# AdaLN modulation matmuls rebuilt around a VectorE block transpose, with a reordered startup pipeline and a new split of the final output tile

A Trainium2 kernel in Tile, reviewed for correctness before it was run.

## The reference

~~~python
import jax, jax.numpy as jnp
from jax import lax
import numpy as np
D_MODEL = 1024
BATCH = 1
SEQ = 512
DEPTH = 1
DEC_BATCH = 8
DEC_SEQ = 4
PAST_LEN = 1024
PAGE_SIZE = 128
EPS = 1e-6
GLA_HEADS = 4
GLA_DK = D_MODEL // 2 // GLA_HEADS
GLA_DV = D_MODEL // GLA_HEADS
GLA_RANK = 16
GLA_TAU = 16.0
GLA_CHUNK = 64
GLA_SCALE = GLA_DK ** -0.5
DSW_GROUPS = ((128, 1), (512, 4), (2048, 16))
DSW_N_GROUPS = len(DSW_GROUPS)
DSW_HEADS = 4
DSW_HEAD_DIM = 64
DSW_SCALE = DSW_HEAD_DIM ** -0.5
BAND_BLOCK = 128
ROPE_THETA = 10000.0
D_FF = -(-8 * D_MODEL // (3 * 256)) * 256
GLA_QK_W = GLA_HEADS * GLA_DK
GLA_V_W = GLA_HEADS * GLA_DV
DSW_W = DSW_N_GROUPS * DSW_HEADS * DSW_HEAD_DIM
DSW_OUT_W = DSW_HEADS * DSW_HEAD_DIM
IN_SIZES = (GLA_QK_W, GLA_QK_W, GLA_V_W, GLA_V_W, GLA_RANK, DSW_W, DSW_W, DSW_W, D_MODEL, D_MODEL)
IN_W = sum(IN_SIZES)
IN_OFFSETS = tuple(int(o) for o in np.cumsum(IN_SIZES)[:-1])
kernel_name = "gla_dilated_window_hybrid_adaln_step"
def _rmsnorm(x, g):
    xf = x.astype(jnp.float32)
    y = xf * lax.rsqrt(jnp.mean(xf * xf, axis=-1, keepdims=True) + EPS)
    return (y * g.astype(jnp.float32)).astype(x.dtype)
def _rope(x, pos):
    half = x.shape[-1] // 2
    inv = ROPE_THETA ** (-jnp.arange(half, dtype=jnp.float32) / half)
    ang = pos[:, None] * inv[None, :]
    cos, sin = jnp.cos(ang)[:, None, :], jnp.sin(ang)[:, None, :]
    xf = x.astype(jnp.float32)
    x1, x2 = xf[..., :half], xf[..., half:]
    return jnp.concatenate([x1 * cos - x2 * sin, x2 * cos + x1 * sin], axis=-1).astype(x.dtype)
def _masked_softmax(s, valid):
    s = jnp.where(valid, s, -jnp.inf)
    m = jnp.max(s, axis=-1, keepdims=True)
    e = jnp.exp(s - m)
    den = jnp.sum(e, axis=-1, keepdims=True)
    return e / den, (m + jnp.log(den))[..., 0]
def _gla(q, k, v, log_a, S0):
    B, T, H, dk = q.shape
    dv = v.shape[-1]
    C = min(GLA_CHUNK, T)
    n = T // C
    f = lambda a: a.astype(jnp.float32).reshape(B, n, C, H, a.shape[-1]).transpose(0, 1, 3, 2, 4)
    qc, kc, vc, lc = f(q) * GLA_SCALE, f(k), f(v), f(log_a)
    b = jnp.cumsum(lc, axis=3)
    b_last = b[:, :, :, -1:, :]
    qg = qc * jnp.exp(b)
    kd = kc * jnp.exp(-b)
    kl = kc * jnp.exp(b_last - b)
    causal = jnp.tril(jnp.ones((C, C), jnp.float32))
    att = jnp.einsum('bnhcd,bnhsd->bnhcs', qg, kd) * causal
    intra = jnp.einsum('bnhcs,bnhsv->bnhcv', att, vc)
    dec = jnp.exp(b_last[:, :, :, 0, :])
    def step(S, inp):
        qg_c, kl_c, v_c, dec_c = inp
        inter = jnp.einsum('bhcd,bhdv->bhcv', qg_c, S)
        S = dec_c[..., None] * S + jnp.einsum('bhcd,bhcv->bhdv', kl_c, v_c)
        return S, inter
    xs = (jnp.moveaxis(qg, 1, 0), jnp.moveaxis(kl, 1, 0), jnp.moveaxis(vc, 1, 0), jnp.moveaxis(dec, 1, 0))
    S_fin, inter = lax.scan(step, S0.astype(jnp.float32), xs)
    o = intra + jnp.moveaxis(inter, 0, 1)
    o = o.transpose(0, 1, 3, 2, 4).reshape(B, T, H, dv)
    return o, S_fin
def _band_attn(q, k, v, max_dist):
    N, L, H, hd = q.shape
    blk = BAND_BLOCK
    nb = -(-L // blk)
    pad = nb * blk - L
    blocks = lambda a: jnp.pad(a, ((0, 0), (0, pad), (0, 0), (0, 0))).reshape(N, nb, blk, H, hd)
    qb, kb, vb = blocks(q), blocks(k), blocks(v)
    def with_prev(a):
        prev = jnp.concatenate([jnp.zeros_like(a[:, :1]), a[:, :-1]], axis=1)
        return jnp.concatenate([prev, a], axis=2)
    kw, vw = with_prev(kb), with_prev(vb)
    s = jnp.einsum('nbqhd,nbkhd->nbhqk', qb, kw).astype(jnp.float32) * DSW_SCALE
    qi = jnp.arange(blk)[:, None] + blk
    ki = jnp.arange(2 * blk)[None, :]
    dist = qi - ki
    kabs = jnp.arange(nb)[:, None, None] * blk - blk + ki[None]
    valid = (dist >= 0) & (dist <= max_dist) & (kabs >= 0)
    p, lse = _masked_softmax(s, valid[None, :, None])
    o = jnp.einsum('nbhqk,nbkhd->nbqhd', p.astype(v.dtype), vw).reshape(N, nb * blk, H, hd)[:, :L]
    lse = lse.transpose(0, 1, 3, 2).reshape(N, nb * blk, H)[:, :L]
    return o, lse
def _dilated_band(q, k, v, dil, n_keys):
    B, T, H, hd = q.shape
    L = T // dil
    fold = lambda a: a.reshape(B, L, dil, H, hd).transpose(0, 2, 1, 3, 4).reshape(B * dil, L, H, hd)
    o, lse = _band_attn(fold(q), fold(k), fold(v), n_keys)
    o = o.reshape(B, dil, L, H, hd).transpose(0, 2, 1, 3, 4).reshape(B, T, H, hd)
    lse = lse.reshape(B, dil, L, H).transpose(0, 2, 1, 3).reshape(B, T, H)
    return o, lse
def _combine(outs, lses):
    w = jax.nn.softmax(jnp.stack(lses, axis=0), axis=0)[..., None]
    return jnp.sum(w * jnp.stack(outs, axis=0).astype(jnp.float32), axis=0)
def _dsw_prompt(q, k, v):
    T = q.shape[1]
    outs, lses, new = [], [], []
    for g, (win, dil) in enumerate(DSW_GROUPS):
        o, lse = _dilated_band(q[:, :, g], k[:, :, g], v[:, :, g], dil, win // dil)
        outs.append(o)
        lses.append(lse)
        keep = min(win, T)
        new.append(jnp.stack([k[:, T - keep:, g], v[:, T - keep:, g]], axis=2))
    return _combine(outs, lses), tuple(new)
def _dsw_sample(q, k, v, caches):
    S = q.shape[1]
    outs, lses, new = [], [], []
    for g, (win, dil) in enumerate(DSW_GROUPS):
        cache = caches[g]
        Wb = cache.shape[1]
        kc = jnp.concatenate([cache[:, :, 0].astype(k.dtype), k[:, :, g]], axis=1)
        vc = jnp.concatenate([cache[:, :, 1].astype(v.dtype), v[:, :, g]], axis=1)
        n_keys = win // dil
        idx = Wb + jnp.arange(S)[:, None] - jnp.arange(n_keys + 1)[None, :] * dil
        valid = idx >= 0
        idxc = jnp.maximum(idx, 0)
        kg, vg = kc[:, idxc], vc[:, idxc]
        s = jnp.einsum('bshd,bskhd->bhsk', q[:, :, g], kg).astype(jnp.float32) * DSW_SCALE
        p, lse = _masked_softmax(s, valid[None, None])
        outs.append(jnp.einsum('bhsk,bskhd->bshd', p.astype(vg.dtype), vg))
        lses.append(lse.transpose(0, 2, 1))
        keep = min(win, Wb + S)
        new.append(jnp.stack([kc[:, Wb + S - keep:], vc[:, Wb + S - keep:]], axis=2))
    return _combine(outs, lses), tuple(new)
def _layer(x, c, pos, S0, caches, norm1_g, norm2_g, w_ada, b_ada, w_in, b_in, w_alpha2, b_alpha2,
           gla_norm_g, w_proj_a, w_proj_b, w_out, w_up, w_down):
    B, T, D = x.shape
    mod = (jax.nn.silu(c) @ w_ada + b_ada).reshape(B, 6, 1, D)
    sh1, sc1, g1, sh2, sc2, g2 = (mod[:, i] for i in range(6))
    h = _rmsnorm(x, norm1_g) * (1 + sc1) + sh1
    proj = h @ w_in + b_in
    gq, gk, gv, gr, glr, dq, dk, dv, ga, gb = jnp.split(proj, IN_OFFSETS, axis=-1)
    heads = lambda a, n: a.reshape(B, T, GLA_HEADS, n)
    log_a = jax.nn.log_sigmoid((glr @ w_alpha2 + b_alpha2).astype(jnp.float32)) / GLA_TAU
    o_a, S_new = _gla(heads(gq, GLA_DK), heads(gk, GLA_DK), heads(gv, GLA_DV), heads(log_a, GLA_DK), S0)
    o_a = (_rmsnorm(o_a, gla_norm_g).reshape(B, T, GLA_V_W) * jax.nn.silu(gr.astype(jnp.float32))).astype(x.dtype)
    dsw = lambda a: a.reshape(B, T, DSW_N_GROUPS * DSW_HEADS, DSW_HEAD_DIM)
    q = _rope(dsw(dq), pos).reshape(B, T, DSW_N_GROUPS, DSW_HEADS, DSW_HEAD_DIM)
    k = _rope(dsw(dk), pos).reshape(B, T, DSW_N_GROUPS, DSW_HEADS, DSW_HEAD_DIM)
    v = dv.reshape(B, T, DSW_N_GROUPS, DSW_HEADS, DSW_HEAD_DIM)
    if caches is None:
        o_b, new_kv = _dsw_prompt(q, k, v)
    else:
        o_b, new_kv = _dsw_sample(q, k, v, caches)
    o_b = o_b.reshape(B, T, DSW_OUT_W).astype(x.dtype)
    merged = jax.nn.sigmoid(ga) * (o_a @ w_proj_a) + jax.nn.sigmoid(gb) * (o_b @ w_proj_b)
    x = x + g1 * (merged @ w_out)
    h2 = _rmsnorm(x, norm2_g) * (1 + sc2) + sh2
    u1, u2 = jnp.split(h2 @ w_up, 2, axis=-1)
    x = x + g2 * ((jax.nn.silu(u1) * u2) @ w_down)
    return x, S_new, new_kv
def setup_inputs(seed: int = 0) -> dict:
    key = jax.random.key(seed)
    ks = jax.random.split(key, 24)
    nrm = lambda k, shape, scale: jax.random.normal(k, shape, jnp.float32) * scale
    D = D_MODEL
    kv_shape = lambda win: (DEPTH, DEC_BATCH, min(win, PAST_LEN), 2, DSW_HEADS, DSW_HEAD_DIM)
    return {
        "x_prompt": nrm(ks[0], (BATCH, SEQ, D), 1.0),
        "x_sample": nrm(ks[1], (DEC_BATCH, DEC_SEQ, D), 1.0),
        "state_gla": nrm(ks[2], (DEPTH, DEC_BATCH, GLA_HEADS, GLA_DK, GLA_DV), 1.0),
        "cache_kv_w128": nrm(ks[3], kv_shape(DSW_GROUPS[0][0]), 1.0),
        "cache_kv_w512": nrm(ks[4], kv_shape(DSW_GROUPS[1][0]), 1.0),
        "cache_kv_w2048": nrm(ks[5], kv_shape(DSW_GROUPS[2][0]), 1.0),
        "c_prompt": nrm(ks[6], (BATCH, D), 1.0),
        "c_sample": nrm(ks[7], (DEC_BATCH, D), 1.0),
        "norm1_g": 1.0 + nrm(ks[8], (DEPTH, D), 0.05),
        "norm2_g": 1.0 + nrm(ks[9], (DEPTH, D), 0.05),
        "w_ada": nrm(ks[10], (DEPTH, D, 6 * D), 0.5 * D ** -0.5),
        "b_ada": nrm(ks[11], (DEPTH, 6 * D), 0.02),
        "w_in": nrm(ks[12], (DEPTH, D, IN_W), D ** -0.5),
        "b_in": nrm(ks[13], (DEPTH, IN_W), 0.02),
        "w_alpha2": nrm(ks[14], (DEPTH, GLA_RANK, GLA_QK_W), GLA_RANK ** -0.5),
        "b_alpha2": nrm(ks[15], (DEPTH, GLA_QK_W), 0.1),
        "gla_norm_g": 1.0 + nrm(ks[16], (DEPTH, GLA_DV), 0.05),
        "w_proj_a": nrm(ks[17], (DEPTH, GLA_V_W, D), GLA_V_W ** -0.5),
        "w_proj_b": nrm(ks[18], (DEPTH, DSW_OUT_W, D), DSW_OUT_W ** -0.5),
        "w_out": nrm(ks[19], (DEPTH, D, D), D ** -0.5),
        "w_up": nrm(ks[20], (DEPTH, D, 2 * D_FF), D ** -0.5),
        "w_down": nrm(ks[21], (DEPTH, D_FF, D), D_FF ** -0.5),
        "normf_g": 1.0 + nrm(ks[22], (D,), 0.05),
    }
def reference(x_prompt, x_sample, state_gla, cache_kv_w128, cache_kv_w512, cache_kv_w2048, c_prompt, c_sample,
              norm1_g, norm2_g, w_ada, b_ada, w_in, b_in, w_alpha2, b_alpha2, gla_norm_g, w_proj_a, w_proj_b,
              w_out, w_up, w_down, normf_g):
    pos_p = jnp.arange(x_prompt.shape[1], dtype=jnp.float32)
    pos_s = PAST_LEN + jnp.arange(x_sample.shape[1], dtype=jnp.float32)
    S0_p = jnp.zeros((x_prompt.shape[0], GLA_HEADS, GLA_DK, GLA_DV), jnp.float32)
    xp, xs = x_prompt, x_sample
    sp_list, kvp_list, ss_list, kvs_list = [], [], [], []
    for l in range(DEPTH):
        lw = (norm1_g[l], norm2_g[l], w_ada[l], b_ada[l], w_in[l], b_in[l], w_alpha2[l], b_alpha2[l],
              gla_norm_g[l], w_proj_a[l], w_proj_b[l], w_out[l], w_up[l], w_down[l])
        xp, s_p, kv_p = _layer(xp, c_prompt, pos_p, S0_p, None, *lw)
        xs, s_s, kv_s = _layer(xs, c_sample, pos_s, state_gla[l],
                               (cache_kv_w128[l], cache_kv_w512[l], cache_kv_w2048[l]), *lw)
        sp_list.append(s_p)
        kvp_list.append(kv_p)
        ss_list.append(s_s)
        kvs_list.append(kv_s)
    y_prompt = _rmsnorm(xp, normf_g)
    y_sample = _rmsnorm(xs, normf_g)
    state_gla_p = jnp.stack(sp_list).astype(x_prompt.dtype)
    kv128_p = jnp.stack([kv[0] for kv in kvp_list])
    kv512_p = jnp.stack([kv[1] for kv in kvp_list])
    kv2048_p = jnp.stack([kv[2] for kv in kvp_list])
    state_gla_s = jnp.stack(ss_list).astype(state_gla.dtype)
    kv128_s = jnp.stack([kv[0] for kv in kvs_list])
    kv512_s = jnp.stack([kv[1] for kv in kvs_list])
    kv2048_s = jnp.stack([kv[2] for kv in kvs_list])
    return (y_prompt, y_sample, state_gla_p, kv128_p, kv512_p, kv2048_p, state_gla_s, kv128_s, kv512_s, kv2048_s)
_drawn_inputs = setup_inputs
def setup_inputs(seed=0):
    import zlib
    import numpy as np
    out = dict(_drawn_inputs(seed))
    spreads = {}
    factors = {'norm2_g': 4.054, 'gla_norm_g': 8.0}
    for name, (base, spread) in spreads.items():
        noise = np.random.default_rng([zlib.crc32(name.encode()), seed]).standard_normal(out[name].shape)
        drawn = base * np.exp(spread * noise) if base else spread * noise
        out[name] = __import__('jax').numpy.asarray(drawn.astype(out[name].dtype))
    for name, factor in factors.items():
        out[name] = (out[name] * factor).astype(out[name].dtype)
    return out
~~~

## The kernel before

This version passed the check below.

Parts that the change does not touch are left out, as marked.

~~~python
from contextlib import ExitStack
import numpy as np
import concourse.bass as bass
from concourse import mybir
F32 = mybir.dt.float32
F32R = mybir.dt.float32r
AF = mybir.ActivationFunctionType
ALU = mybir.AluOpType
AX = mybir.AxisListType
PSUM = bass.MemoryType.PSUM
D = 1024
NP = 512
NB = 8
NS = 4
T = NP + NB * NS
NH = T // 2
KD = D // 128
DFF = 2816
KF = DFF // 128
PAST = 1024
EPS = 1e-6
OFF = dict(gq=0, gk=512, gv=1024, gr=2048, glr=3072, dq=3088, dk=3856, dv=4624, ga=5392, gb=6416)
NEG = -1.0e30
FT = {}
for _n, _c in (("gk", 4), ("gq", 4), ("dk", 6), ("dq", 6), ("gr", 8), ("ga", 8), ("gb", 8)):
    for _i in range(_c):
        FT[(_n, _i)] = len(FT)
NFT = len(FT)
CA = {}
_o = 0
for _n, _w in (("cP", 256), ("sel", 9), ("ident", 128), ("n1g", 8), ("n2g", 8), ("nfg", 8), ("bada", 48),
               ("bft", NFT), ("glrb", 1), ("ba2", 4), ("glag", 2), ("sel32", 32), ("rsel", 4), ("gms", 32),
               ("dm", 4), ("ms0", 132), ("mb", 8), ("negi", 2)):
    CA[_n] = (_o, _o + _w)
    _o += _w
NA = _o
CB = ["cos", "sin", "wal4", "glrw", "bvs", "glam", "m12", "pm0", "pm1", "bvg0", "bvg1", "bvd0", "bvd1"]
NRAW = 2112
GB_ORDER = [("gb", m) for m in range(6)] + [("pb", 0), ("pb", 1), ("gb", 6), ("pb", 2), ("pb", 3), ("gb", 7)]
GB_ORDER += [("pb", m) for m in range(4, 8)]
def up_order():
    seq = []
    for m in range(KF):
        seq += [("u1", m), ("u2", m)]
    return seq
def _tables():
    f = np.float32
    half = 32
    inv = (10000.0 ** (-(np.arange(half, dtype=f) / f(half)).astype(np.float64))).astype(f)
    pos = np.concatenate([np.arange(NP, dtype=f), np.tile(PAST + np.arange(NS, dtype=f), NB)])
# ... lines 51 to 55 left out
def prep(inp):
    f = np.float32
    inp = {k: np.asarray(v) for k, v in inp.items()}
    W = inp["w_in"][0]
    A = {}
# ... lines 61 to 65 left out
    def ft(n, i):
        return W[:, OFF[n] + 128 * i: OFF[n] + 128 * (i + 1)]
    A["ws"] = np.ascontiguousarray(np.concatenate([ft("gk", 0), ft("gk", 1), ft("gk", 2)], 1).reshape(KD, 128, 384))
    sl = [slab(ft("gk", 3))] + [slab(ft("gq", i)) for i in range(4)]
    sl += [slab(W[:, 1024 + 512 * n:1024 + 512 * (n + 1)]) for n in range(2)]
# ... lines 71 to 90 left out
    sl += [slab(wd[:, 128 * m:128 * (m + 1)]) for m in range(7)]
    wl = np.zeros((128, 24 * 128), f)
    wl[:, :KF * 128] = slab(wd[:, 896:])
    A["wlast"] = np.ascontiguousarray(wl.reshape(128, 6, 512).transpose(1, 0, 2))
    cols = np.concatenate(sl, 1)
    npc = -(-cols.shape[1] // 2048)
    full = np.zeros((128, npc * 2048), f)
    full[:, :cols.shape[1]] = cols
    A["wst"] = np.ascontiguousarray(full.reshape(128, npc, 2048).transpose(1, 0, 2))
    wa = inp["w_ada"][0]
    pcs = []
    def adap(c0, c1):
        pcs.append(slab(np.concatenate([wa[:, c0:c0 + 128], wa[:, c1:c1 + 128]], 1)))
    for t in range(8):
        adap(128 * t, 1024 + 128 * t)
    for t in range(0, 8, 2):
        adap(2048 + 128 * t, 2048 + 128 * (t + 1))
    for t in range(8):
        adap(3072 + 128 * t, 4096 + 128 * t)
    for t in range(0, 8, 2):
        adap(5120 + 128 * t, 5120 + 128 * (t + 1))
    A["wada"] = np.ascontiguousarray(np.stack(pcs))
    ca = np.zeros((128, NA), f)
    def put(n, v):
        a, b = CA[n]
        ca[:v.shape[0], a:b] = v.reshape(v.shape[0], -1)
    c = np.concatenate([inp["c_prompt"], inp["c_sample"]], 0)
    cp = np.zeros((128, KD, 32), f)
    cp[:, :, :9] = c.T.reshape(KD, 128, 9).transpose(1, 0, 2)
    put("cP", cp)
    p = np.arange(128)
    sel = np.zeros((128, 9), f)
    for i in range(9):
        sel[p % 32 == i, i] = 1
    put("sel", sel)
    put("ident", np.eye(128, dtype=f))
    col = lambda v: np.ascontiguousarray(v.reshape(-1, 128).T)
    put("n1g", col(inp["norm1_g"][0]))
    put("n2g", col(inp["norm2_g"][0]))
    put("nfg", col(inp["normf_g"]))
    put("bada", col(inp["b_ada"][0]))
    b = inp["b_in"][0]
    bft = np.zeros((128, NFT), f)
    for (n, i), j in FT.items():
        bft[:, j] = b[OFF[n] + 128 * i:OFF[n] + 128 * (i + 1)]
    put("bft", bft)
    glrb = np.zeros((128, 1), f)
    glrb[:16, 0] = b[3072:3088]
    put("glrb", glrb)
    put("ba2", col(inp["b_alpha2"][0]))
    put("glag", col(inp["gla_norm_g"][0]))
    s32 = np.zeros((128, 32), f)
    for i in range(32):
        s32[p % 32 == i, i] = 1
    put("sel32", s32)
    rs = np.zeros((128, 4), f)
    for s in range(4):
        rs[32 * s:32 * s + 4, s] = 1
    put("rsel", rs)
    tb, ts = np.arange(32) // 4, np.arange(32) % 4
    gms = ((tb[:, None] == tb[None, :]) & (ts[:, None] <= ts[None, :])).astype(f)
    put("gms", np.tile(gms, (4, 1)))
    dm = np.zeros((128, 4), f)
    for s in range(4):
        for h in range(4):
            dm[32 * s + h, h] = 1
    put("dm", dm)
    ms0 = np.zeros((128, 132), f)
    for s in range(4):
        r = np.arange(132)
        ok = (r >= s) & (r <= 128 + s)
        ms0[32 * s:32 * s + 32, ~ok] = NEG
    put("ms0", ms0)
    mb = np.zeros((128, 8), f)
    for i in range(8):
        mb[(p % 32) // 4 == i, i] = 1
    put("mb", mb)
    put("negi", -0.125 * np.eye(2, dtype=f))
    A["ca"] = ca
    cb = np.zeros((len(CB), 128, T), f)
    def putb(n, v, c0=0):
        i = CB.index(n)
# ... lines 173 to 175 left out
    putb("sin", sin)
    wal = np.zeros((4, 32, 512), f)
    wal[:, :16] = inp["w_alpha2"][0][None]
    putb("wal4", wal.reshape(128, 512))
    wg = np.zeros((128, KD, 32), f)
    wg[:, :, :16] = slab(W[:, 3072:3088]).reshape(128, KD, 16)
    putb("glrw", wg.reshape(128, 256))
# ... lines 183 to 192 left out
    putb("m12", np.concatenate([m1, m2], 1))
    pm = np.zeros((96, 8, 128), f)
    for g in range(3):
        for t in range(32):
# ... lines 197 to 214 left out
    c0, c1, c2 = inp["cache_kv_w128"], inp["cache_kv_w512"], inp["cache_kv_w2048"]
    k0 = np.zeros((128, NB, 2, 132), f)
    k0[..., :128] = kT(c0)
    A["kg0"] = k0.reshape(128, NRAW)
# ... lines 219 to 230 left out
OUTS = {
# ... lines 232 to 274 left out
class Body:
# ... lines 276 to 280 left out
    def t2(self, name="t", dt=F32, pool=None):
        self.nid += 1
        return (pool or self.heap).tile([128, T], dt, tag="t2", name="%s_%d" % (name, self.nid))
    def kv(self, name="kv"):
        self.nid += 1
        return self.kvp.tile([128, NRAW], F32, tag="kv", name="%s_%d" % (name, self.nid))
    def mm(self):
        self.nid += 1
        return self.pmm.tile([128, 2, 512], F32, tag="mm", name="mm_%d" % self.nid)
    def sd(self):
        self.nid += 1
        return self.psd.tile([128, 512], F32, tag="sd", name="sd_%d" % self.nid)
    def c(self, n):
        a, b = CA[n]
        return self.ca[:, a:b]
    def bias(self, n, i):
        j = CA["bft"][0] + FT[(n, i)]
        return self.ca[:, j:j + 1]
# ... lines 299 to 341 left out
    def w_dma(self, upto):
        while self.npiece < min(upto, self.total):
            self.nid += 1
            t = self.rawp.tile([128, 2048], F32, tag="raw", name="raw_%d" % self.npiece)
# ... lines 346 to 348 left out
    def w_split(self, upto):
        while self.nchunk <= min(upto, 2 * self.total - 1):
# ... lines 351 to 354 left out
            hi = self.hip.tile([128, 1024], F32R, tag="hi", name="hi_%d" % c)
            lo = self.hip.tile([128, 1024], F32R, tag="lo", name="lo_%d" % c)
            self.nc.scalar.copy(hi, src)
            self.nc.vector.tensor_sub(lo, src, hi)
            self.chunks[c] = (hi, lo)
            self.chunks.pop(c - 4, None)
            self.nchunk += 1
            if c % 2 == 1:
                self.raw.pop(p - 3, None)
                self.w_dma(p + 3)
    def w_heap(self, n):
# ... lines 366 to 370 left out
        while b < self.pos:
            w = min(4, self.pos - b)
            c, o = divmod(b, 8)
            if c in self.chunks:
                hi, lo = (t[:, o * 128:(o + w) * 128] for t in self.chunks[c])
            else:
                self.w_dma(b // 16 + 1)
                src = self.raw[b // 16][:, (b % 16) * 128:(b % 16 + w) * 128]
                hi, lo = self.t2("wh", F32R)[:, :w * 128], self.t2("wl", F32R)[:, :w * 128]
                self.nc.scalar.copy(hi, src)
                self.nc.vector.tensor_sub(lo, src, hi)
            out += [(hi[:, i * 128:i * 128 + 128], lo[:, i * 128:i * 128 + 128]) for i in range(w)]
            b += w
            if b % 16 == 0:
# ... lines 385 to 387 left out
    def w_get(self, n):
# ... lines 389 to 391 left out
        assert (b + n - 1) // 8 == c
        self.w_split(c + 1)
        hi, lo = self.chunks[c]
        return hi[:, o * 128:(o + n) * 128], lo[:, o * 128:(o + n) * 128]
    @staticmethod
    def halves(ps):
        return [ps[:, 0, :NH], ps[:, 1, :NH]]
    def mm_k(self, outs, w, x, first, last):
        wh, wl = w
        xh, xl = x
        nc = self.nc
        for h in range(2):
            nc.tensor.matmul(outs[h], lhsT=wh, rhs=xh[:, h * NH:(h + 1) * NH], start=first, stop=False)
        for h in range(2):
            nc.tensor.matmul(outs[h], lhsT=wh, rhs=xl[:, h * NH:(h + 1) * NH], start=False, stop=False)
        for h in range(2):
            nc.tensor.matmul(outs[h], lhsT=wl, rhs=xh[:, h * NH:(h + 1) * NH], start=False, stop=last)
    def fm_tile(self, X, ws=None):
        ps = self.mm()
        outs = self.halves(ps)
        n = len(X)
        for k in range(n):
            self.mm_k(outs, ws[k] if ws else self.w_get(1), X[k], k == 0, k == n - 1)
        return ps
    @staticmethod
    def two(t):
        return t[:, :].rearrange("p (h n) -> p h n", h=2)
    def split(self, src, name, pool=None):
        hi = self.t2(name + "h", F32R, pool)
        lo = self.t2(name + "l", F32R, pool)
        self.nc.scalar.copy(hi, src)
        self.nc.vector.tensor_sub(lo, src, hi)
        return hi, lo
    def ada_load(self, p):
        t = self.kv("ada")
        self.nc.sync.dma_start(t[:, :2048], self.I["wada"][p])
        return t
    def ada_mm(self, w, psum):
        nc = self.nc
        pa = psum()
        c = self.csil
        for k in range(KD):
            j = k % 4
            nc.tensor.matmul(pa[32 * j:32 * j + 32, :256], lhsT=c[:, 32 * k:32 * k + 32],
                             rhs=w[:, 256 * k:256 * k + 256], start=(k < 4), stop=(k >= 4))
        sb = self.sm.tile([128, 256], F32, tag="adasb", name="adasb_%d" % self.bump(), bufs=2)
        nc.scalar.copy(sb, pa[:, :256])
        return sb, pa
    def ada_sum(self, t):
        sb, pa = t
        nc = self.nc
        sel = self.c("sel")
        nc.tensor.matmul(pa[:, 256:265], lhsT=sb[:, 0:128], rhs=sel, start=True, stop=True)
        nc.tensor.matmul(pa[:, 272:281], lhsT=sb[:, 128:256], rhs=sel, start=True, stop=True)
        return pa[:, 256:288]
    def ada_shift_scale(self, po, A, B, ng, ish, isc, t):
        nc = self.nc
        ba, b1 = self.c("bada"), self.b1
        nc.vector.tensor_scalar(B[:, t, :], po[:, 0:9], ba[:, 8 * ish + t:8 * ish + t + 1], None, op0=ALU.add)
        nc.vector.tensor_scalar(A[:, t, :], po[:, 16:25], b1[:, 8 * isc + t:8 * isc + t + 1], ng[:, t:t + 1],
                                op0=ALU.add, op1=ALU.mult)
    def ada_gate(self, po, G, ig, t):
        nc = self.nc
        ba = self.c("bada")
        for e in range(2):
            i = 8 * ig + t + e
            nc.vector.tensor_scalar(G[:, t + e, :], po[:, 16 * e:16 * e + 9], ba[:, i:i + 1], None, op0=ALU.add)
    def ada_rest(self):
        jobs = list(range(8, 24))
        nxt = self.ada_load(jobs[0])
        prev = None
        yield
        for n, p in enumerate(jobs + [None]):
            if prev is not None:
                q, t = prev
                po = self.ada_sum(t)
                if q < 12:
                    self.ada_gate(po, self.G1, 2, 2 * (q - 8))
                elif q < 20:
                    self.ada_shift_scale(po, self.A2, self.B2, self.c("n2g"), 3, 4, q - 12)
                else:
                    self.ada_gate(po, self.G2, 5, 2 * (q - 20))
            if p is not None:
                cur = nxt
                nxt = self.ada_load(p + 1) if p < 23 else None
                prev = (p, self.ada_mm(cur, self.sd))
            yield
    def bc(self, v):
        return v.unsqueeze(2).to_broadcast([128, 8, 4])
    def modulate(self, dst, src, A, B, t, c0=0, c1=T):
        nc = self.nc
        e = min(c1, NP)
        nc.scalar.activation(dst[:, c0:e], src[:, c0:e], AF.Identity, bias=B[:, t, 0:1], scale=A[:, t, 0:1])
        if c1 == T:
            s3 = src[:, NP:T].rearrange("p (b s) -> p b s", s=4)
            d3 = dst[:, NP:T].rearrange("p (b s) -> p b s", s=4)
            nc.vector.tensor_mul(d3, s3, self.bc(A[:, t, 1:9]))
            nc.vector.tensor_add(d3, d3, self.bc(B[:, t, 1:9]))
    def rstd(self, psh, scale, eps):
        nc = self.nc
        r = self.t2("rstd")
        for h in range(2):
            nc.scalar.activation(r[:, h * NH:(h + 1) * NH], psh[h], AF.Ln, bias=eps, scale=scale)
        nc.scalar.activation(r, r, AF.Exp, scale=-0.5)
        return r
    def run(self):
        nc, tc, I, O = self.nc, self.tc, self.I, self.O
        with ExitStack() as es:
            P = lambda **k: es.enter_context(tc.tile_pool(**k))
            self.cp = P(name="const", bufs=1)
            self.sm = P(name="small", bufs=2)
            self.heap = P(name="heap", bufs=59)
            self.rawp = P(name="rawp", bufs=3)
            self.hip = P(name="hip", bufs=2)
            es.enter_context(tc.manual_schedule())
            with ExitStack() as em:
                Q = lambda **k: em.enter_context(tc.tile_pool(**k))
                self.kvp = Q(name="kvp", bufs=2)
                self.cm = Q(name="cmid", bufs=1)
                self.startup()
                self.psd = P(name="psd", bufs=4, space=PSUM)
                self.pmm = P(name="pmm", bufs=2, space=PSUM)
                self.mixers()
                self.mid()
            self.heap2 = P(name="heap2", bufs=14)
            self.ffn()
    def startup(self):
        nc, I = self.nc, self.I
        self.w_init()
        self.ca = self.cp.tile([128, NA], F32, name="ca")
        nc.scalar.dma_start(self.ca, I["ca"])
        x = [self.t2("x") for _ in range(KD)]
        for k in range(KD):
            nc.sync.dma_start(x[k], I["xT"][k])
        ada, ws = {}, {}
        def load(k):
            if k % 5 < 2:
                ada[k] = self.kv("ada")
            else:
                ada[k] = self.rawp.tile([128, 2048], F32, tag="raw", name="ada_%d" % self.bump())
            nc.sync.dma_start(ada[k][:, :2048], I["wada"][k])
            ws[k] = self.t2("ws")
            nc.sync.dma_start(ws[k][:, :384], I["ws"][k])
        for k in range(5):
            load(k)
        self.ones = self.cp.tile([128, 128], F32, name="ones")
        nc.vector.memset(self.ones, 1.0)
        self.eps = self.cp.tile([128, 2], F32, name="eps")
        nc.vector.memset(self.eps[:, 0:1], EPS)
        nc.vector.memset(self.eps[:, 1:2], EPS * 128.0)
        self.b1 = self.cp.tile([128, 48], F32, name="b1")
        nc.vector.tensor_scalar_add(self.b1, self.c("bada"), 1.0)
        self.csil = self.cp.tile([128, 256], F32, name="csil")
        cP = self.c("cP")
        self.act_set(6)
        nc.scalar.activation(self.csil, cP, AF.Exp, scale=-1.0)
        nc.vector.tensor_scalar_add(self.csil, self.csil, 1.0)
        nc.vector.reciprocal(self.csil, self.csil)
        nc.vector.tensor_mul(self.csil, self.csil, cP)
        mk = lambda n: self.cp.tile([128, 8, 9], F32, name=n)
        self.A2, self.B2, self.G1, self.G2 = mk("A2"), mk("B2"), mk("G1"), mk("G2")
        A, B = mk("A1"), mk("B1")
        self.hs = self.cp.tile([128, KD, 32], F32, name="hs")
        self.dec = self.cp.tile([128, 4, 8], F32, name="dec")
        self.fac = self.cp.tile([128, 4, 3, 8], F32, name="fac")
        nc.gpsimd.memset(self.fac, 1.0)
        self.h = []
        with self.tc.tile_pool(name="pstart", bufs=1, space=PSUM) as pp:
            acc = lambda: pp.tile([128, 2, 512], F32, tag="acc", bufs=3, name="acc_%d" % self.bump())
            s1 = lambda: pp.tile([128, 512], F32, tag="s1", bufs=2, name="s1_%d" % self.bump())
            pa = s1()
            ps = acc()
            pw = acc()
            def warm(n):
                for _ in range(n):
                    nc.tensor.matmul(pw[:, 0, :128], lhsT=self.ones, rhs=self.ones, start=True, stop=True)
            warm(34)
            sq = [self.t2("sq") for _ in range(KD)]
            for k in range(KD):
                nc.scalar.activation(sq[k], x[k], AF.Square)
                if k > 1:
                    nc.vector.tensor_add(sq[k % 2], sq[k % 2], sq[k])
            ss = sq[0]
            nc.vector.tensor_add(ss, ss, sq[1])
            for h in range(2):
                nc.tensor.matmul(ps[:, h, :NH], lhsT=self.ones, rhs=ss[:, h * NH:(h + 1) * NH], start=True, stop=True)
            r = self.rstd(self.halves(ps), 1.0 / D, self.eps[:, 0:1])
            wsp = {}
            def early(k):
                (nc.gpsimd if k % 3 == 2 else nc.vector).tensor_mul(x[k], x[k], r)
                wk = ws.pop(k)
                wh, wl = self.t2("wsh", F32R), self.t2("wsl", F32R)
                nc.scalar.copy(wh[:, :384], wk[:, :384])
                nc.gpsimd.tensor_sub(wl[:, :384], wk[:, :384], wh[:, :384])
                wsp[k] = (wh, wl)
            def prep(k, t):
                self.ada_shift_scale(self.ada_sum(t), A, B, self.c("n1g"), 0, 1, k)
                self.modulate(x[k], x[k], A, B, k)
                self.h.append(self.split(x[k], "h"))
                nc.gpsimd.tensor_copy(self.hs[:, k, :], x[k][:, NP:T])
            t = self.ada_mm(ada.pop(0), lambda: pa)
            warm(4)
            early(0)
            prep(0, t)
            t = self.ada_mm(ada.pop(1), s1)
            early(1)
            warm(4)
            accs = [acc() for _ in range(3)]
            for k in range(KD):
                if t:
                    prep(k + 1, t)
                if k + 2 < KD:
                    early(k + 2)
                if k + 5 < KD:
                    load(k + 5)
                elif k + 5 < KD + 3:
                    if k + 5 == KD:
                        self.gw = self.cbt("glrw", 256), self.cbt("wal4", 512)
                    self.w_dma(k + 6 - KD)
                wh, wl = wsp.pop(k)
                for m in range(3):
                    self.mm_k(self.halves(accs[m]), (wh[:, 128 * m:128 * m + 128], wl[:, 128 * m:128 * m + 128]),
                              self.h[k], k == 0, k == KD - 1)
                    if m == 1:
                        t = self.ada_mm(ada.pop(k + 2), s1) if k + 2 < KD else None
            self.w_split(0)
            p2 = [s1(), s1()]
            w = self.gw[0]
            for k in range(KD):
                j = k % 4
                for h in range(2):
                    nc.tensor.matmul(p2[h][32 * j:32 * j + 32, :NH], lhsT=w[:, 32 * k:32 * k + 32],
                                     rhs=x[k][:, h * NH:(h + 1) * NH], start=(k < 4), stop=(k >= 4))
            self.kd = {}
            for m in range(3):
                self.kd[m] = self.evac_bias(accs[m], "gk", m)
            self.w_split(1)
            self.lr = self.t2("lr")
            for h in range(2):
                nc.scalar.activation(self.lr[:, h * NH:(h + 1) * NH], p2[h][:, :NH], AF.Identity, bias=self.c("glrb"))
    def bump(self):
        self.nid += 1
        return self.nid
    def evac_bias(self, ps, n, i):
        t = self.t2(n)
        self.nc.scalar.activation(self.two(t), ps[:, :, :NH], AF.Identity, bias=self.bias(n, i))
        return t
    def gates(self):
        nc = self.nc
        wal = self.gw[1]
        lr, self.lr, self.gw = self.lr, None, None
        rm = self.t2("rm")
        nc.gpsimd.memset(rm, 1.0)
        nc.gpsimd.memset(rm[:, 0:NP:64], 0.0)
        nc.gpsimd.memset(rm[:, NP:T:4], 0.0)
        yield
        self.eb, self.enb = {}, {}
        for hd in range(4):
            b2 = self.c("ba2")[:, hd:hd + 1]
            ab, mn = self.t2("ab"), self.t2("mn")
            for h in range(2):
                z = self.sd()
                nc.tensor.matmul(z[:, :NH], lhsT=wal[:, 128 * hd:128 * hd + 128], rhs=lr[:, h * NH:(h + 1) * NH],
                                 start=True, stop=True)
                sl = slice(h * NH, (h + 1) * NH)
                nc.scalar.activation(ab[:, sl], z[:, :NH], AF.Abs, bias=b2)
                nc.vector.tensor_scalar(mn[:, sl], z[:, :NH], b2, 0.0, op0=ALU.add, op1=ALU.min)
            nc.scalar.activation(ab, ab, AF.Exp, scale=-1.0)
            nc.scalar.activation(ab, ab, AF.Ln, bias=1.0)
            nc.vector.tensor_sub(mn, mn, ab)
            cum = self.t2("cum")
            nc.vector.tensor_tensor_scan(cum, rm, mn, 0.0, op0=ALU.mult, op1=ALU.add)
            yield
            eb, enb = self.t2("eb"), self.t2("enb")
            nc.scalar.activation(eb, cum, AF.Exp, scale=1.0 / 16)
            nc.scalar.activation(enb, cum, AF.Exp, scale=-1.0 / 16)
            fac = self.fac[:, hd]
            nc.gpsimd.tensor_copy(self.dec[:, hd, :], eb[:, NP + 3:T:4])
# ... lines 670 to 674 left out
    def gla_prep(self, hd):
        nc = self.nc
        kd, qg = self.kd[hd], self.qg[hd]
        nc.gpsimd.tensor_mul(kd, kd, self.enb.pop(hd))
        ch = lambda t: t[:, :NP].rearrange("p (c t) -> p c t", t=64)
        f = lambda i: self.fac[:, hd, i, :].unsqueeze(2).to_broadcast([128, 8, 64])
        kl, km, qp = self.t2("kl"), self.t2("km"), self.t2("qp")
        nc.gpsimd.tensor_mul(ch(kl), ch(kd), f(0))
# ... lines 683 to 687 left out
    def gla_head(self, hd):
        nc = self.nc
        ident = self.c("ident")
        kl, km, qp = self.gp.pop(hd)
        kd, qg = self.kd[hd], self.qg[hd]
        r = slice(32 * hd, 32 * hd + 32)
        ps, pa = self.sd(), self.sd()
        for j in range(4):
            nc.tensor.transpose(ps[:, 128 * j:128 * j + 128], kl[:, 128 * j:128 * j + 128], ident)
        klt = self.t2("klt")
        nc.scalar.copy(klt[:, :NP], ps)
        for j in range(4):
            s = 128 * j
            nc.tensor.matmul(pa[:, s:s + 64], lhsT=kd[:, s:s + 128], rhs=qg[:, s:s + 64], start=True, stop=True)
            nc.tensor.matmul(pa[:, s + 64:s + 128], lhsT=km[:, s:s + 128], rhs=qg[:, s + 64:s + 128], start=True, stop=True)
        att = self.t2("att")
        nc.vector.tensor_mul(att[:, :NP].rearrange("p (j c) -> p j c", j=4), pa[:, :].rearrange("p (j c) -> p j c", j=4),
                             self.glam[:, 0:128].unsqueeze(1).to_broadcast([128, 4, 128]))
        pq = self.sd()
        nc.tensor.matmul(pq[r, :128], lhsT=kl[:, NP:T], rhs=ident, start=True, stop=True)
        nc.tensor.matmul(pq[r, 128:160], lhsT=kd[:, NP:T], rhs=qg[:, NP:T], start=True, stop=True)
        nc.scalar.copy(self.kls[r, :], pq[r, :128])
        nc.vector.tensor_mul(self.ats[r, :], pq[r, 128:160], self.c("gms")[r, :])
        self.kd[hd] = None
        if hd < 3:
            self.gla_prep(hd + 1)
        yield
        v = lambda j: self.v[hd // 2][j][:, 256 * (hd % 2):256 * (hd % 2) + 256]
        S = {}
        us = [self.sd(), self.sd()]
        st = [self.t2("S"), self.t2("S")]
        o = lambda j: slice(256 * (j % 2), 256 * (j % 2) + 256)
        for j in range(4):
            nc.tensor.matmul(us[j // 2][:, o(j)], lhsT=klt[:, 128 * j:128 * j + 128], rhs=v(j), start=True, stop=True)
        for j in range(4):
            u, t = us[j // 2][:, o(j)], st[j // 2][:, o(j)]
# ... lines 724 to 747 left out
    def gla_sample(self):
# ... lines 749 to 765 left out
        ot = self.sm.tile([128, 256], F32, tag="osT", name="osT", bufs=1)
# ... lines 767 to 836 left out
    def v_sample(self, pa, todo, n):
# ... lines 838 to 842 left out
        todo.clear()
    def v_rows(self, sb, c0, dst, r, bias):
        q = self.sd()
        self.nc.tensor.matmul(q[r, :256], lhsT=self.c("sel32"), rhs=sb[:, c0:c0 + 256], start=True, stop=True)
# ... lines 847 to 942 left out
    def attn_pair(self, pair):
        nc = self.nc
        ident = self.c("ident")
        P = {}
        mx = self.sm.tile([128, 2, 12], F32, tag="mx", name="mx%d" % pair, bufs=1)
# ... lines 948 to 951 left out
        A = [self.sd(), self.sd()]
# ... lines 953 to 962 left out
        B = [self.sd(), self.sd()]
# ... lines 964 to 974 left out
        for g in (1, 2):
            qq, kk = self.q[g][pair], self.k[g][pair]
            C = [self.sd(), self.sd()]
# ... lines 978 to 997 left out
        M = self.t2("M")
# ... lines 999 to 1010 left out
        nm = self.sm.tile([128, 16], F32, tag="nm", name="nm%d" % pair, bufs=1)
        nc.vector.tensor_copy(nm, ps[:, :16])
        PT = {}
# ... lines 1014 to 1064 left out
    def attn_sample(self):
        nc, I, O = self.nc, self.I, self.O
        ident = self.c("ident")
        qbd = [self.cm.tile([128, 32, 32], F32, tag="bd", name="qbd%d" % p, bufs=2) for p in range(2)]
# ... lines 1069 to 1145 left out
        M = self.sm.tile([128, 3, 8], F32, tag="sM", name="sM", bufs=1)
# ... lines 1147 to 1153 left out
        den = self.sm.tile([128, 3, 8], F32, tag="sden", name="sden", bufs=1)
# ... lines 1155 to 1163 left out
        dmr = self.sm.tile([128, 8, 4], F32, tag="dmr", name="dmr", bufs=1)
        nc.vector.tensor_mul(dmr, self.c("dm").unsqueeze(1).to_broadcast([128, 8, 4]),
                             den[:, 0, :].unsqueeze(2).to_broadcast([128, 8, 4]))
        pnc = self.sm.tile([128, 96], F32, tag="pnc", name="pnc", bufs=1)
# ... lines 1168 to 1279 left out
    def mixers(self):
# ... lines 1281 to 1285 left out
        self.kls = self.cm.tile([128, 128], F32, name="kls")
        self.ats = self.cm.tile([128, 32], F32, name="ats")
        self.vs = self.cm.tile([128, 256], F32, name="vs")
        self.vsd = self.cm.tile([128, 256], F32, name="vsd")
        self.qgbd = self.cm.tile([128, 4, 8, 32], F32, tag="bd", name="qgbd", bufs=2)
        nc.gpsimd.memset(self.qgbd, 0.0)
        self.qsm = self.cm.tile([128, 6, 32], F32, name="qsm")
        self.ksm = self.cm.tile([128, 6, 32], F32, name="ksm")
# ... lines 1294 to 1399 left out
    COLS = ((0, NH), (NH, T))
    def residual(self, ph, G, m, half):
# ... lines 1402 to 1410 left out
        tmp = self.sm.tile([128, 32], F32, tag="rtmp", name="rtmp_%d" % self.bump(), bufs=2)
# ... lines 1412 to 1445 left out
    def last_rstd(self, half, more=None):
# ... lines 1447 to 1456 left out
        nc.scalar.activation(r[:, c0:c1], r[:, c0:c1], AF.Exp, scale=-0.5)
    def half_tile(self, out, X, ws, half, k0=0, k1=None):
        c0, c1 = self.COLS[half]
        n = len(X)
# ... lines 1461 to 1495 left out
    def h2_half(self, k, half):
# ... lines 1497 to 1499 left out
        A, B = self.A2, self.B2
# ... lines 1501 to 1508 left out
        if half == 1:
            if k == 0:
                xs = self.xs
                v = lambda t: t[:, :, 1:9].unsqueeze(3).to_broadcast([128, KD, 8, 4])
                x4 = xs[:, :, :].rearrange("p k (b s) -> p k b s", s=4)
                nc.gpsimd.tensor_mul(xs, xs, self.rst[:, NP:T].unsqueeze(1).to_broadcast([128, KD, 32]))
                nc.gpsimd.tensor_mul(x4, x4, v(A))
                nc.gpsimd.tensor_add(x4, x4, v(B))
            nc.gpsimd.tensor_copy(hi[:, NP:T], self.xs[:, k, :])
            nc.gpsimd.tensor_sub(lo[:, NP:T], self.xs[:, k, :], hi[:, NP:T])
        def rest():
            nc.vector.scalar_tensor_tensor(out=lo[:, c0:e], in0=xa[:, c0:e], scalar=B[:, k, 0:1], in1=hi[:, c0:e],
                                           op0=ALU.add, op1=ALU.subtract)
        return rest
    def h2_next(self, k, half):
        self.pend.append(self.h2_half(k, half))
        if len(self.pend) > 1:
            self.pend.pop(0)()
    def up_evac(self, n, m, halves, hs=(0, 1)):
        nc = self.nc
# ... lines 1529 to 1537 left out
        if n == "u2" and hs[-1] == 1:
            self.act[m] = self.split(self.su.pop(m), "act", self.heap2 if m < 7 else None)
    def ffn(self):
        nc, I, O = self.nc, self.I, self.O
        L0, L1, L2 = self.lanes
        self.act = [None] * KF
        self.su = {}
        uo = up_order()
        ps3 = [[t] for t in self.halves(self.mm()) + [self.mm()[:, 0, :NH]]]
        ws = self.ws3
        for half in range(2):
            for k in range(0 if half else 3, KD):
                self.h2_next(k, half)
            self.pend.pop(0)()
            if half == 1:
                for i in range(3):
                    self.up_evac(*uo[i], ps3[i], (0,))
                    ps3[i].append(self.sd()[:, :NH])
                self.w_split(self.pos // 8 + 1)
            c0, c1 = self.COLS[half]
            seq = [(k, m) for k in range(KD) for m in range(3)]
            seq = [(0, 0), (0, 1), (1, 0), (1, 1), (0, 2), (1, 2)] + seq[6:]
            for k, m in seq:
                hi, lo = self.h2[k]
                wh, wl = ws[3 * k + m]
                out = ps3[m][half]
                nc.tensor.matmul(out, lhsT=wh, rhs=hi[:, c0:c1], start=(k == 0), stop=False)
                nc.tensor.matmul(out, lhsT=wl, rhs=hi[:, c0:c1], start=False, stop=False)
                nc.tensor.matmul(out, lhsT=wh, rhs=lo[:, c0:c1], start=False, stop=(k == KD - 1))
                if (half, k, m) == (0, 2, 0):
                    self.last_rstd(1)
        h2 = self.h2
        self.h2 = self.xa = self.ws3 = None
        self.rst = self.ssq = self.sqh = ws = None
        L0.append(self.copy_rest())
        for i in range(3):
            self.up_evac(*uo[i], ps3[i], (1,))
        for i in range(3, 2 * KF):
            ps = self.fm_tile(h2)
            self.up_evac(*uo[i], self.halves(ps))
            self.pump()
        h2 = None
        act = self.act
        ws = []
        L1.append(self.last_weights(ws))
        for m in range(7):
            ps = self.fm_tile(act)
            for h in range(2):
                self.residual(ps[:, h, :NH], self.G2, m, h)
            self.sumsq_add(m)
            nc.scalar.mul(self.x[m], self.x[m], self.c("nfg")[:, m:m + 1])
            if m == 6:
                self.act_set(6)
            self.pump()
        while any(self.lanes) or self.late:
            self.pump()
        def out(half):
            c0, c1 = self.COLS[half]
            x7 = self.x[7][:, c0:c1]
            nc.scalar.mul(x7, x7, self.c("nfg")[:, 7:8])
            for j in range(4):
                y = self.t2("yout")
                for i in (2 * j, 2 * j + 1):
                    eng = nc.gpsimd if i in (3, 5) else nc.vector
                    eng.tensor_mul(y[:, (i % 2) * NH:(i % 2 + 1) * NH], self.x[i][:, c0:c1], self.rst[:, c0:c1])
                (nc.scalar if j % 2 and half else nc.sync).dma_start(
                    O["y"][2 * j:2 * j + 2, :, c0:c1].rearrange("m p t -> p m t"),
                    y[:, :2 * NH].rearrange("p (m t) -> p m t", m=2))
        pss = [self.mm()[:, 0, :NH] for _ in range(2)]
        self.sqh = {}
        for half in range(2):
            ps = pss[half]
            self.half_tile(ps, act, ws, half, 0, 12)
            if half == 1:
                self.last_rstd(0, self.sqh[7])
                out(0)
            self.half_tile(ps, act, ws, half, 12, KF)
            self.residual(ps, self.G2, 7, half)
            c0, c1 = self.COLS[half]
            if half == 0:
                self.sqh[7] = self.t2("sq")
            nc.scalar.activation(self.sqh[7][:, c0:c1], self.x[7][:, c0:c1], AF.Square)
        self.last_rstd(1, self.sqh[7])
        out(1)
    def last_weights(self, ws):
        prev = None
        for i in range(7):
            nxt = None
            if i < 6:
                nxt = self.t2("wlast")
                self.nc.sync.dma_start(nxt[:, :512], self.I["wlast"][i])
            if prev is not None:
                hi, lo = self.t2("wh", F32R), self.t2("wl", F32R)
                self.nc.scalar.copy(hi[:, :512], prev[:, :512])
                self.nc.vector.tensor_sub(lo[:, :512], prev[:, :512], hi[:, :512])
                ws += [(hi[:, 128 * j:128 * j + 128], lo[:, 128 * j:128 * j + 128]) for j in range(4)]
            prev = nxt
            yield
# ... lines 1636 to 1642 left out
def kernel(**inputs):
# ... lines 1644 to 1648 left out
    for name, a in prep(inputs).items():
        arrays["in_%s_dram" % name] = a
        I[name] = nc.dram_tensor("in_%s_dram" % name, a.shape, F32, kind="ExternalInput").ap()
    for name, shape in OUTS.items():
        O[name] = nc.dram_tensor("out_%s_dram" % name, shape, F32, kind="ExternalOutput").ap()
# ... lines 1654 to 1658 left out
~~~

## The change

The modulation vectors are now accumulated fully in PSUM, with each group of 32 output features in its own partition quadrant, and turned feature-major by one 32×32 block transpose. This replaces the copy, the two selection matmuls and the `sel` constant. Startup sums the RMSNorm squares directly on the PE, moves the scale and weight-split work from GpSimd to VectorE, and runs the low-rank projection before the last accumulation step to shorten the critical path. At the end, the last down-projection tile is split earlier, and the output multiplies are shared differently between GpSimd and VectorE.

~~~diff
--- before.py
+++ after.py
@@ -27,9 +27,9 @@
         FT[(_n, _i)] = len(FT)
 NFT = len(FT)
 CA = {}
 _o = 0
-for _n, _w in (("cP", 256), ("sel", 9), ("ident", 128), ("n1g", 8), ("n2g", 8), ("nfg", 8), ("bada", 48),
+for _n, _w in (("cP", 256), ("ident", 128), ("n1g", 8), ("n2g", 8), ("nfg", 8), ("bada", 48),
                ("bft", NFT), ("glrb", 1), ("ba2", 4), ("glag", 2), ("sel32", 32), ("rsel", 4), ("gms", 32),
                ("dm", 4), ("ms0", 132), ("mb", 8), ("negi", 2)):
     CA[_n] = (_o, _o + _w)
     _o += _w
@@ -118,12 +118,8 @@
     cp = np.zeros((128, KD, 32), f)
     cp[:, :, :9] = c.T.reshape(KD, 128, 9).transpose(1, 0, 2)
     put("cP", cp)
     p = np.arange(128)
-    sel = np.zeros((128, 9), f)
-    for i in range(9):
-        sel[p % 32 == i, i] = 1
-    put("sel", sel)
     put("ident", np.eye(128, dtype=f))
     col = lambda v: np.ascontiguousarray(v.reshape(-1, 128).T)
     put("n1g", col(inp["norm1_g"][0]))
     put("n2g", col(inp["norm2_g"][0]))
@@ -428,44 +424,40 @@
         return t
     def ada_mm(self, w, psum):
         nc = self.nc
         pa = psum()
-        c = self.csil
         for k in range(KD):
-            j = k % 4
-            nc.tensor.matmul(pa[32 * j:32 * j + 32, :256], lhsT=c[:, 32 * k:32 * k + 32],
-                             rhs=w[:, 256 * k:256 * k + 256], start=(k < 4), stop=(k >= 4))
-        sb = self.sm.tile([128, 256], F32, tag="adasb", name="adasb_%d" % self.bump(), bufs=2)
-        nc.scalar.copy(sb, pa[:, :256])
-        return sb, pa
-    def ada_sum(self, t):
-        sb, pa = t
-        nc = self.nc
-        sel = self.c("sel")
-        nc.tensor.matmul(pa[:, 256:265], lhsT=sb[:, 0:128], rhs=sel, start=True, stop=True)
-        nc.tensor.matmul(pa[:, 272:281], lhsT=sb[:, 128:256], rhs=sel, start=True, stop=True)
-        return pa[:, 256:288]
+            wk = w[:, 256 * k:256 * k + 256].rearrange("p (t j i) -> p t j i", t=2, j=4)
+            for j in range(4):
+                nc.tensor.matmul(pa[32 * j:32 * j + 32, :64].rearrange("p (t i) -> p t i", t=2),
+                                 lhsT=self.csil[:, 32 * k:32 * k + 32], rhs=wk[:, :, j, :],
+                                 start=(k == 0), stop=(k == KD - 1))
+        return pa
+    def ada_turn(self, pa):
+        t = self.sm.tile([128, 64], F32, tag="adat", name="adat_%d" % self.bump(), bufs=2)
+        self.nc.vector.transpose(t, pa[:, :64])
+        return t
     def ada_shift_scale(self, po, A, B, ng, ish, isc, t):
         nc = self.nc
         ba, b1 = self.c("bada"), self.b1
         nc.vector.tensor_scalar(B[:, t, :], po[:, 0:9], ba[:, 8 * ish + t:8 * ish + t + 1], None, op0=ALU.add)
-        nc.vector.tensor_scalar(A[:, t, :], po[:, 16:25], b1[:, 8 * isc + t:8 * isc + t + 1], ng[:, t:t + 1],
+        nc.vector.tensor_scalar(A[:, t, :], po[:, 32:41], b1[:, 8 * isc + t:8 * isc + t + 1], ng[:, t:t + 1],
                                 op0=ALU.add, op1=ALU.mult)
     def ada_gate(self, po, G, ig, t):
         nc = self.nc
         ba = self.c("bada")
         for e in range(2):
             i = 8 * ig + t + e
-            nc.vector.tensor_scalar(G[:, t + e, :], po[:, 16 * e:16 * e + 9], ba[:, i:i + 1], None, op0=ALU.add)
+            nc.vector.tensor_scalar(G[:, t + e, :], po[:, 32 * e:32 * e + 9], ba[:, i:i + 1], None, op0=ALU.add)
     def ada_rest(self):
         jobs = list(range(8, 24))
         nxt = self.ada_load(jobs[0])
         prev = None
         yield
         for n, p in enumerate(jobs + [None]):
             if prev is not None:
                 q, t = prev
-                po = self.ada_sum(t)
+                po = self.ada_turn(t)
                 if q < 12:
                     self.ada_gate(po, self.G1, 2, 2 * (q - 8))
                 elif q < 20:
                     self.ada_shift_scale(po, self.A2, self.B2, self.c("n2g"), 3, 4, q - 12)
@@ -558,78 +550,89 @@
         self.h = []
         with self.tc.tile_pool(name="pstart", bufs=1, space=PSUM) as pp:
             acc = lambda: pp.tile([128, 2, 512], F32, tag="acc", bufs=3, name="acc_%d" % self.bump())
             s1 = lambda: pp.tile([128, 512], F32, tag="s1", bufs=2, name="s1_%d" % self.bump())
-            pa = s1()
             ps = acc()
             pw = acc()
             def warm(n):
                 for _ in range(n):
                     nc.tensor.matmul(pw[:, 0, :128], lhsT=self.ones, rhs=self.ones, start=True, stop=True)
-            warm(34)
-            sq = [self.t2("sq") for _ in range(KD)]
+            warm(16)
             for k in range(KD):
-                nc.scalar.activation(sq[k], x[k], AF.Square)
-                if k > 1:
-                    nc.vector.tensor_add(sq[k % 2], sq[k % 2], sq[k])
-            ss = sq[0]
-            nc.vector.tensor_add(ss, ss, sq[1])
-            for h in range(2):
-                nc.tensor.matmul(ps[:, h, :NH], lhsT=self.ones, rhs=ss[:, h * NH:(h + 1) * NH], start=True, stop=True)
+                sq = self.t2("sq")
+                if k in (3, 5, 7):
+                    nc.vector.tensor_mul(sq, x[k], x[k])
+                else:
+                    nc.scalar.activation(sq, x[k], AF.Square)
+                for h in range(2):
+                    nc.tensor.matmul(ps[:, h, :NH], lhsT=self.ones, rhs=sq[:, h * NH:(h + 1) * NH],
+                                     start=(k == 0), stop=(k == KD - 1))
+            t0 = self.ada_mm(ada.pop(0), s1)
             r = self.rstd(self.halves(ps), 1.0 / D, self.eps[:, 0:1])
             wsp = {}
+            def scale(k, t):
+                self.ada_shift_scale(self.ada_turn(t), A, B, self.c("n1g"), 0, 1, k)
             def early(k):
-                (nc.gpsimd if k % 3 == 2 else nc.vector).tensor_mul(x[k], x[k], r)
+                nc.vector.tensor_mul(x[k], x[k], r)
+            def weights(k):
                 wk = ws.pop(k)
                 wh, wl = self.t2("wsh", F32R), self.t2("wsl", F32R)
                 nc.scalar.copy(wh[:, :384], wk[:, :384])
-                nc.gpsimd.tensor_sub(wl[:, :384], wk[:, :384], wh[:, :384])
+                nc.vector.tensor_sub(wl[:, :384], wk[:, :384], wh[:, :384])
                 wsp[k] = (wh, wl)
-            def prep(k, t):
-                self.ada_shift_scale(self.ada_sum(t), A, B, self.c("n1g"), 0, 1, k)
+            def prep(k):
                 self.modulate(x[k], x[k], A, B, k)
-                self.h.append(self.split(x[k], "h"))
+                hi, lo = self.t2("hh", F32R), self.t2("hl", F32R)
+                nc.scalar.copy(hi, x[k])
+                if k + 1 < KD:
+                    early(k + 1)
+                nc.vector.tensor_sub(lo, x[k], hi)
+                if k + 1 < KD:
+                    weights(k + 1)
+                self.h.append((hi, lo))
                 nc.gpsimd.tensor_copy(self.hs[:, k, :], x[k][:, NP:T])
-            t = self.ada_mm(ada.pop(0), lambda: pa)
+            scale(0, t0)
+            weights(0)
+            early(0)
             warm(4)
-            early(0)
-            prep(0, t)
             t = self.ada_mm(ada.pop(1), s1)
-            early(1)
+            prep(0)
             warm(4)
             accs = [acc() for _ in range(3)]
             for k in range(KD):
                 if t:
-                    prep(k + 1, t)
-                if k + 2 < KD:
-                    early(k + 2)
+                    scale(k + 1, t)
+                    prep(k + 1)
                 if k + 5 < KD:
                     load(k + 5)
                 elif k + 5 < KD + 3:
                     if k + 5 == KD:
                         self.gw = self.cbt("glrw", 256), self.cbt("wal4", 512)
                     self.w_dma(k + 6 - KD)
+                if k == KD - 1:
+                    self.w_split(0)
+                    self.low_rank(x, [s1(), s1()])
                 wh, wl = wsp.pop(k)
                 for m in range(3):
                     self.mm_k(self.halves(accs[m]), (wh[:, 128 * m:128 * m + 128], wl[:, 128 * m:128 * m + 128]),
                               self.h[k], k == 0, k == KD - 1)
                     if m == 1:
                         t = self.ada_mm(ada.pop(k + 2), s1) if k + 2 < KD else None
-            self.w_split(0)
-            p2 = [s1(), s1()]
-            w = self.gw[0]
-            for k in range(KD):
-                j = k % 4
-                for h in range(2):
-                    nc.tensor.matmul(p2[h][32 * j:32 * j + 32, :NH], lhsT=w[:, 32 * k:32 * k + 32],
-                                     rhs=x[k][:, h * NH:(h + 1) * NH], start=(k < 4), stop=(k >= 4))
             self.kd = {}
             for m in range(3):
                 self.kd[m] = self.evac_bias(accs[m], "gk", m)
             self.w_split(1)
-            self.lr = self.t2("lr")
-            for h in range(2):
-                nc.scalar.activation(self.lr[:, h * NH:(h + 1) * NH], p2[h][:, :NH], AF.Identity, bias=self.c("glrb"))
+    def low_rank(self, h, p2):
+        nc = self.nc
+        w = self.gw[0]
+        for k in range(KD):
+            j = k % 4
+            for i in range(2):
+                nc.tensor.matmul(p2[i][32 * j:32 * j + 32, :NH], lhsT=w[:, 32 * k:32 * k + 32],
+                                 rhs=h[k][:, i * NH:(i + 1) * NH], start=(k < 4), stop=(k >= 4))
+        self.lr = self.t2("lr")
+        for i in range(2):
+            nc.scalar.activation(self.lr[:, i * NH:(i + 1) * NH], p2[i][:, :NH], AF.Identity, bias=self.c("glrb"))
     def bump(self):
         self.nid += 1
         return self.nid
     def evac_bias(self, ps, n, i):
@@ -1597,22 +1600,22 @@
             nc.scalar.mul(x7, x7, self.c("nfg")[:, 7:8])
             for j in range(4):
                 y = self.t2("yout")
                 for i in (2 * j, 2 * j + 1):
-                    eng = nc.gpsimd if i in (3, 5) else nc.vector
+                    eng = nc.gpsimd if i in (2, 4, 6) else nc.vector
                     eng.tensor_mul(y[:, (i % 2) * NH:(i % 2 + 1) * NH], self.x[i][:, c0:c1], self.rst[:, c0:c1])
                 (nc.scalar if j % 2 and half else nc.sync).dma_start(
                     O["y"][2 * j:2 * j + 2, :, c0:c1].rearrange("m p t -> p m t"),
                     y[:, :2 * NH].rearrange("p (m t) -> p m t", m=2))
         pss = [self.mm()[:, 0, :NH] for _ in range(2)]
         self.sqh = {}
         for half in range(2):
             ps = pss[half]
-            self.half_tile(ps, act, ws, half, 0, 12)
+            self.half_tile(ps, act, ws, half, 0, 5)
             if half == 1:
                 self.last_rstd(0, self.sqh[7])
                 out(0)
-            self.half_tile(ps, act, ws, half, 12, KF)
+            self.half_tile(ps, act, ws, half, 5, KF)
             self.residual(ps, self.G2, 7, half)
             c0, c1 = self.COLS[half]
             if half == 0:
                 self.sqh[7] = self.t2("sq")
~~~

## The check

The check is the build for the chip, then a run in the instruction-level simulator with its race detector on. The run must end, and the outputs must be finite and agree with the reference within bounds. The ways it can end:

A. it passes
B. a data race: two accesses to the same memory (SBUF, PSUM or DRAM) that nothing orders, a PSUM bank conflict among them
C. a semaphore race: a wait that different increments can meet, or an increment or clear that is not ordered with a wait and can change what the wait sees
D. deadlock or hang: instructions wait on each other for ever, whether the build finds the cycle, the simulator stops, or the run times out
E. NaN or inf turns up in an output or on the way
F. wrong values: finite, but they differ from the reference by more than the check allows
G. a read of memory that was never written or still holds another tile's data, or an access out of bounds
H. the build refuses the kernel: no space, an operand or instruction that the hardware rules do not allow, or a check of the builder such as low-precision accumulation
I. the chip stops the program with an error

## The review, before the run

**Layout of the new ada path.** `wk[:, :, j, :]` is [128, 2, 32], so `pa[32j+c, 32t+i]` holds the sum over all eight k of `csil` for condition c times weight column 128t+32j+i. A blockwise transpose gives `t[32j+i, 32t+c]`, which is feature p = 32j+i of half t. Readers take `po[:, 0:9]` and `po[:, 32:41]`, and gates take `32 * e`, so all of them match. Condition columns 9..31 come from zero-padded `cP`. They give 0.5·0 = 0, so they are finite.

**PSUM accumulation bits.** Four groups are open in one bank, each with `start=(k == 0)`. The Trainium skill's PSUM page says a start clears the bank only on the quadrants written. Each group owns quadrant j, so no start clears another group's bits. The old code also opened four quadrant groups in one bank. All 128×64 words are written before the transpose reads them.

**The transpose.** The skill's VectorE page describes independent 32×32 blocks, which is exactly what is needed here. Source and destination are both fp32 [128, 64], and VectorE may read PSUM. This call does not appear elsewhere in the visible code, so builder acceptance is the least certain point.

**Square sums.** `ps[:, h, :NH]` for h = 0 and 1 lie in separate banks. Each starts at k=0 and stops at k=7, and `rstd` reads them after the last. Every `sq` is fully written by ACT or DVE.

**s1 slots (2).** Eight ada tiles are followed by two for `low_rank`.
- The third, written at loop k=0, needs the first, which `scale(0, t0)` has already read.
- The ninth and tenth need ada 6 and ada 7, read by `scale` at loop k=5 and k=6, before k=7.
- Holding `t0` in a local is no worse than the old `pa`, `ps` and `pw` locals.

**acc slots (3).** `pw`, `ps` and three `accs` come in the same order as before. `ps` is released by `rstd`, and `pw` has no reader.

**kv and raw slots.** The `load(k + 5)` and `w_dma` positions are unchanged relative to `ada.pop`. `w_split(0)` now runs at k=7. Piece 0 was requested at k=3 into the slot of ada 3, which was consumed at k=1.

**Heap slots (59).** Startup makes about 63 `t2` tiles. Around k=7 the live ones are x 8, h 16, about four weight halves, and a few others, so roughly 35.

**Startup indices.**
- `weights(0)` is explicit, and `prep(k)` calls `weights(k+1)` and `early(k+1)`, so each index 0..7 is done once.
- `ws[5]` is loaded at k=0 and popped at k=3. `ws[7]` is loaded at k=2 and popped at k=5.
- `self.h[k]` and `wsp[k]` exist when iteration k consumes them.
- `if t:` now tests a tile instead of a tuple. An ordinary object is truthy, and `None` still ends the chain.

**Engine cycles.** DVE waits for ACT's `hi` copy. ACT waits for DVE's sample columns and `early`, which come earlier in program order. PE waits for both. No engine waits on something later in its own queue.

**low_rank.** It reads modulated `x`, complete after `prep(7)` at k=6. `gw` was loaded at k=3. The matmuls and bias are the old ones, and `accs` sit in other banks.

**ada_rest.** The sd tile is read at the same yield as before. `adat` (bufs=2) is consumed at once.

**Tail.** `ws` is complete because the lanes are drained before the split. The ranges 0..5 and 5..22 cover every k once. `half_tile`'s body is not shown, so it must not depend on an even boundary. In `out`, GpSimd and VectorE write disjoint halves of `y` from SBUF tiles, as before with other indices.

**Numerics.** The products are still fp32 and the hi/lo split is unchanged. Summation order differs.

**Removed constant.** The visible users of `sel` and `ada_sum` are all replaced. A use in omitted code is unlikely.

Least trust: `nc.vector.transpose(t, pa[:, :64])`, then the unseen `half_tile` body.

A 0.86, B 0.01, C 0.01, D 0.03, E 0.01, F 0.03, G 0.01, H 0.04, I 0.00

Forecast: A

## The result

The version passed the check. It also gave the right result on a Trainium2 chip.

## Which parts matter

Each of these was run through the same check:

- the change without its part at lines 611 to 631 (from `wh, wl = wsp.pop(k)`) of the kernel before: passed the check

## Why

**Layout of the turned modulation.** `wk[:, :, j, :]` takes 32 weight columns from each 128-column half. `pa[32j+c, 32t+i]` therefore holds condition c against column 128t+32j+i.

`self.nc.vector.transpose(t, pa[:, :64])` turns each 32×32 block by itself, which is what the Trainium skill's VectorE page states. The result is `t[32j+i, 32t+c]`, one feature per partition. All readers match it: `po[:, 0:9]`, `po[:, 32:41]` and `po[:, 32 * e:32 * e + 9]`.

By reading, a single stale 16 would have broken this quietly. Columns 16 to 24 are padding conditions, where `cP` is zero and so is its SiLU, so the matmul's part of a scale or gate would have been lost and the bias part alone kept: finite and wrong (not run).

**Accumulation.** Each quadrant now sums eight terms, with `start=(k == 0)` and `stop=(k == KD - 1)`. The skill's PSUM page says a start clears the bank's written-bits only on the quadrants it writes, so four groups can be open in one bank. Keeping the old `start=(k < 4)` would have restarted each quadrant at k=1, 2 and 3 and lost three terms (not run). The square sums start and stop once per `h`, in separate banks.

**PSUM slots.** Tag `s1` has two slots and gets ten tiles: ada 0 to 7, then two for `low_rank`. Loop trip k writes ada k+2 at `m == 1`, after `scale(k + 1, t)` in the same trip. Ada 6 and 7 are turned in trips 5 and 6, and the low-rank tiles come in trip 7. Calling `low_rank` before ada 6 and 7 had been turned would have needed slots still in use. Tag `acc` has three slots; the last reader of `ps`, in `rstd`, and the last write to `pw` both precede the `accs` that reuse those slots.

**Startup order across engines.** In `prep(k)`, DVE runs `early(k + 1)` before `tensor_sub(lo, x[k], hi)`, so it has work while ACT makes `hi`. For its data the ACT copy waits for `modulate` and, before that, `early(k)`, both earlier in code. The subtractions wait for ACT copies that are also earlier. No engine waits on later work of its own queue. `weights(0)` and `early(0)` are called explicitly and `prep` covers 1 to 7, so each `x[k]` is scaled once. A second call would have multiplied by `r` twice.

**Weight pieces.** Tag `raw` has three slots. The third weight piece, asked for in trip 5, needs the slot of ada 7, whose last reader is `ada_mm` at `m == 1` of that same trip, later in code. The waiter precedes the holder's last reader. That reader's weights come from ada 7's load in trip 2, and the PE work ahead of it also uses loads from trip 2 or before, so the visible code shows no cycle. The previous version had the same order.

**Low-rank move.** `low_rank` reads `x` after `prep(7)` and `gw` loaded in trip 3. The run with lines 611 to 631 left as they were also passed. If that part includes the call inserted just before `wh, wl = wsp.pop(k)`, as its starting line suggests, both placements passed the check.

**Tail.** Ranges 0 to 5 and 5 to `KF` cover each k once. GpSimd and VectorE write disjoint halves of `y`.

**Not settled.** No run isolates the transpose, the square sums or the tail. The error margins are not shown, and most of the bodies of `half_tile` and `last_rstd` is left out.

## On a chip

This version also gave the right result on a Trainium2 chip, which the result states, so the VectorE transpose out of PSUM and the four quadrant groups in one bank hold there for this run. The skill's PSUM page says data and written-bits persist from earlier kernels; the visible modulation and square-sum groups open with a start, so by the code they do not rely on that state. Whether the reordering saves time rests on nothing shown.

## The review in hindsight

The forecast was right. The deciding step was the index derivation "A blockwise transpose gives `t[32j+i, 32t+c]`, which is feature p = 32j+i of half t", followed by checking every reader against the new offset 32. The `s1` count of ten tiles over two slots, tied to trips 5, 6 and 7, closed a second risk.

The place it named as least trusted, builder acceptance of the transpose, was settled by the pass.

One count stopped early. For the raw slots it followed only piece 0 into the slot of ada 3. The tightest case is the third piece, requested in trip 5 before ada 7's last reader in code. It is harmless, since that order is unchanged and the reader's load is earlier. The review's line that the `w_dma` positions are unchanged relative to `ada.pop` covers it, though the count itself did not reach it.

## What to carry to other kernels

When a reduction through a selector matmul is replaced by a block transpose, write out the index of one element through matmul, transpose and reader, and check every reader's offset, because padded columns give finite wrong numbers. When several accumulation groups, each with its own start, are open at once in one PSUM bank, check that each owns its quadrants and that its start flag is set on its first matmul and on no later one. When work moves earlier in a pipeline, recount the slots of its tag trip by trip, to the last tile.
